# A change to a kernel

A Trainium2 kernel in raw Bass. Each change is traced through the code before it is run; then its result is given, and at the end why.

## The inputs

From the reference program:

~~~python
D_MODEL = 1024
BATCH = 1
SEQ = 1024
DEPTH = 2
GRID_W = 64
HEAD_DIM = 64
N_BRANCH = 4
BRANCH_W = 256
Q_BLOCK = 128
ROPE_THETA = 10000.0
EPS = 1e-6
NEG_INF = -1e30
MLA_HEADS = 4
MLA_Q_LORA = 256
MLA_KV_LORA = 128
MLA_NOPE = 64
MLA_ROPE = 32
MLA_V = 64
GQA_HEADS = 4
GQA_KV_HEADS = 2
DIL_PATTERNS = ((128, 1), (512, 4), (2048, 16))
DIL_GROUPS = 3
DIL_HEADS = 4
WIN_HEADS = 4
WIN_KV_HEADS = 2
WIN_HALF = 128
WIN_BLOCK = 128
T5_BUCKETS = 32
T5_MAX_DIST = 1024
T5_HEADS = DIL_GROUPS * DIL_HEADS + WIN_HEADS
IN_WIDTHS = (
    MLA_Q_LORA, MLA_KV_LORA, MLA_ROPE,
    GQA_HEADS * HEAD_DIM, GQA_KV_HEADS * HEAD_DIM, GQA_KV_HEADS * HEAD_DIM,
    DIL_GROUPS * DIL_HEADS * HEAD_DIM, DIL_GROUPS * DIL_HEADS * HEAD_DIM, DIL_GROUPS * DIL_HEADS * HEAD_DIM,
    WIN_HEADS * HEAD_DIM, WIN_KV_HEADS * HEAD_DIM, WIN_KV_HEADS * HEAD_DIM,
    N_BRANCH * BRANCH_W,
    N_BRANCH * D_MODEL,
)
IN_WIDTH = sum(IN_WIDTHS)
_drawn_inputs = setup_inputs
def setup_inputs(seed: int = 0) -> dict:
    key = jax.random.key(seed)
    ks = jax.random.split(key, 16)
    f32 = jnp.float32
    def nrm(k, shape, scale):
        return jax.random.normal(k, shape, f32) * scale
    def gain(k, shape):
        return 1.0 + 0.05 * jax.random.normal(k, shape, f32)
    return {
        "x": nrm(ks[0], (BATCH, SEQ, D_MODEL), 1.0),
        "norm_g": gain(ks[1], (DEPTH, D_MODEL)),
        "w_in": nrm(ks[2], (DEPTH, D_MODEL, IN_WIDTH), D_MODEL ** -0.5),
        "mla_q_norm_g": gain(ks[3], (DEPTH, MLA_Q_LORA)),
        "mla_kv_norm_g": gain(ks[4], (DEPTH, MLA_KV_LORA)),
        "w_mla_q_up": nrm(ks[5], (DEPTH, MLA_Q_LORA, MLA_HEADS * (MLA_NOPE + MLA_ROPE)), MLA_Q_LORA ** -0.5),
        "w_mla_kv_up": nrm(ks[6], (DEPTH, MLA_KV_LORA, MLA_HEADS * (MLA_NOPE + MLA_V)), MLA_KV_LORA ** -0.5),
        "gqa_q_norm_g": gain(ks[7], (DEPTH, HEAD_DIM)),
        "gqa_k_norm_g": gain(ks[8], (DEPTH, HEAD_DIM)),
        "win_sink": nrm(ks[9], (DEPTH, WIN_HEADS), 0.5),
        "t5_table": nrm(ks[10], (T5_BUCKETS, T5_HEADS), 0.2),
        "w_branch": nrm(ks[11], (DEPTH, N_BRANCH, BRANCH_W, D_MODEL), BRANCH_W ** -0.5),
        "w_out": nrm(ks[12], (DEPTH, D_MODEL, D_MODEL), D_MODEL ** -0.5),
        "final_norm_g": gain(ks[13], (D_MODEL,)),
    }
def setup_inputs(seed=0):
    import zlib
    import numpy as np
    out = dict(_drawn_inputs(seed))
    spreads = {}
    factors = {'norm_g': 6.371,
     'mla_q_norm_g': 8.0,
     'mla_kv_norm_g': 8.0,
     'gqa_q_norm_g': 8.0,
     'gqa_k_norm_g': 8.0,
     'win_sink': 8.0,
     't5_table': 4.069}
    for name, (base, spread) in spreads.items():
        noise = np.random.default_rng([zlib.crc32(name.encode()), seed]).standard_normal(out[name].shape)
        drawn = base * np.exp(spread * noise) if base else spread * noise
        out[name] = jnp.asarray(drawn.astype(out[name].dtype))
    for name, factor in factors.items():
        out[name] = (out[name] * factor).astype(out[name].dtype)
    return out
~~~

## The kernel

This version passes the check below. Parts that the changes do not touch are left out, as marked.

~~~python
from contextlib import ExitStack
import numpy as np
import concourse.bass as bass
from concourse import mybir
F32 = mybir.dt.float32
F32R = mybir.dt.float32r
ALU = mybir.AluOpType
ACT = mybir.ActivationFunctionType
AX = mybir.AxisListType
P = 128
S = 1024
D = 1024
# ... lines 13 to 17 left out
BW = 256
BC = BW // P
HD = 64
HEADS = 4
# ... lines 22 to 27 left out
B_OFF = A_W
C_OFF = B_OFF + 512
C_W = 768
D_OFF = C_OFF + 3 * C_W
GATE_OFF = D_OFF + 512
MERGE_OFF = GATE_OFF + NB * BW
# ... lines 34 to 54 left out
def shape_constants():
# ... lines 56 to 58 left out
    for kind, ((half, dilation), stride) in enumerate(zip(PATTERNS + ((WIN, 1),), STRIDES + (1,))):
        onehot[t5_bucket(off * stride), kind, np.arange(TOEP)] = 1.0
        seen = (off * stride % dilation == 0) & (np.abs(off * stride) <= half * dilation)
        mask[kind] = np.where(seen, 0.0, MASKED)
# ... lines 63 to 93 left out
def build(nc, x, norm_g, w_in, q_norm_g, kv_norm_g, w_q_up, w_kv_up, gqa_q_g, gqa_k_g, win_sink,
          t5_table, w_branch, w_out, final_g, c_onehot, c_mask, c_rope_a, c_rope_b, c_ident,
          out):
    with ExitStack() as ctx:
# ... lines 98 to 105 left out
        xres = nc.dram_tensor("xres", [S, D], F32, kind="Internal").ap()
        toep = nc.dram_tensor("toep", [T5_HEADS, P * TOEP], F32, kind="Internal").ap()
        dil_out = nc.dram_tensor("dil_out", [GROUPS, S, BC * 2 * REC], F32, kind="Internal").ap()
# ... lines 109 to 129 left out
        bv = rows_buf[:, 2 * BW:2 * BW + S].rearrange("p (t c) -> p t c", t=ST)
# ... lines 131 to 150 left out
        b_last = rows_buf[:, 2 * BW:2 * BW + 6 * HD]
        yn = rows_buf[:, 0:2 * BW].rearrange("p (b c) -> p b c", b=2)
# ... lines 153 to 210 left out
        ps = ctx.enter_context(nc.psum_tensor("ps", [P, 8, HALF], F32))
# ... lines 212 to 247 left out
        fill_ready = sem("fill_ready")
        fill_freed = sem("fill_freed")
# ... lines 250 to 253 left out
        t_freed_act = sem("t_freed_act")
# ... lines 255 to 260 left out
        stack_rest = sem("stack_rest")
# ... lines 262 to 276 left out
        yh_set = sem("yh_set")
# ... lines 278 to 289 left out
        layer_sems = raw_in + x_in + dil_stored + bias_in + [
            gates_done, gates_ahead, v_rest, pt_high, pair_ready, pair_emptied, w_hi, w_split, params_in,
            upw_in, x_sq, var_set, rstd_set, xn_set, xt_ready, xg_set, xh_set, xl_set, tok_used, tok_ready,
            tok_freed, fill_ready, fill_freed, silu_set, silu_done, t_ready, t_freed_dve, t_freed_act,
# ... lines 294 to 305 left out
        tiles = []
        def tile(parts, branch=None, source="in", kk=None):
            tiles.append((source, parts, branch, kk))
            return len(tiles) - 1
        tgroups = []
        t_counts = {"dve": 0, "act": 0}
        def tgroup(who):
            t_counts[who] += 1
            tgroups.append((who, t_counts[who]))
            return len(tgroups) - 1
        def wait_tbank(eng, g):
            if g >= 2:
                who, n = tgroups[g - 2]
                eng.wait_ge(t_freed_dve if who == "dve" else t_freed_act, n)
        units = []
        o_counts = {"dve": 0, "act": 0}
        def unit(q, k, bias, chunks, who, **more):
            s = len(units)
            w = 2 if bias is None else 1
            ring, size = (2, S) if bias is None else (4, HALF if "sink" in more else 2 * P)
# ... lines 326 to 331 left out
            if bias is None:
# ... lines 333 to 340 left out
        branches = []
        for n in range(NB):
# ... lines 343 to 345 left out
            def gate_tiles(n):
                return [tile([(GATE_OFF + n * BW + c * P, P, 0)]) for c in range(BC)]
            if n < 2:
                b["gate_tiles"] = gate_tiles(n)
            b["passes"] = []
            def merge_tiles(n):
                return [tile([(MERGE_OFF + n * D + c * P, P, 0)], branch=(n, c)) for c in range(KC)]
            if n == 0:
                t = []
                u0 = len(units)
                for st, h, e in ((a, b, c) for a in range(0, ST, 2) for b in range(HEADS) for c in range(2)):
                    unit(aqT[0:QA, h, (st + e) * P:(st + e + 1) * P], akT[0:QA, h, :], None,
                         plain_chunks(lambda j: va[:, j, h, :]), "dve", st=st + e, head=h)
                b["passes"].append(dict(tiles=t, units=(u0, len(units))))
            elif n == 1:
                t = []
                u0 = len(units)
                for st in range(ST):
                    for h in range(HEADS):
                        kv = h // 2
                        unit(bq_stack[:, h, st * P:(st + 1) * P], bk_stack[:, kv, 0, :], None,
                             plain_chunks(lambda j: vb[j][:, kv, :]), "dve", st=st, head=h,
                             k_rest=bk_stack[:, kv, 1, :])
                b["passes"].append(dict(tiles=t, units=(u0, len(units))))
            elif n == 2:
                for g, r in enumerate(STRIDES):
# ... lines 372 to 378 stand in the diff
                        else:
                            nq = L // P
                            windows = [(c, P * j - 64, P) for c in range(r) for j in range(1, nq)]
                            windows += [(c, 0, 64) for c in range(r)] + [(c, L - 64, 64) for c in range(r)]
                        place = {w[:2]: i for i, w in enumerate(windows)}
                        for i in range(8):
                            for e in range(2):
                                cols = slice(e * HD, (e + 1) * HD)
                                if L == P:
                                    k0, nk, b0 = i * P, P, 0
                                    chunks = [(P, 0, cv[hp][:, i, cols])]
                                else:
                                    c, j = divmod(i, L // P)
                                    lo, hi = max(0, j * P - 64), min(L, j * P + 192)
                                    k0, nk, b0 = c * L + lo, hi - lo, lo - (j * P - 64)
                                    chunks, at = [], lo
                                    while at < hi:
                                        m = 64 if at == 0 or at == L - 64 else P
                                        chunks.append((m, at - lo, cv[hp][0:m, place[(c, at)], cols]))
                                        at += m
                                at = min(k0, S - 2 * P)
                                unit(cq_stack[hp][:, e, i * P:(i + 1) * P], ck_stack[hp][e][:, 0, at:at + 2 * P],
                                     table_g[:, hp * 2 + e, b0:b0 + nk], chunks, "act",
                                     st=i, head=hp * 2 + e, e=e, g=g, hp=hp, seen=(k0 - at, nk),
                                     k_rest=ck_stack[hp][e][:, 1, at:at + 2 * P])
                        b["passes"].append(dict(tiles=t, units=(u0, len(units)), g=g, hp=hp, windows=windows))
            else:
# ... lines 406 to 419 left out
                b["passes"].append(dict(tiles=t, units=(u0, len(units)), windows=[(0, P * j, P) for j in range(ST)]))
# ... lines 421 to 423 left out
                b["gate_tiles"] = gate_tiles(n)
            if n == 3:
                branches[2]["merge_tiles"] = merge_tiles(2)
            if n != 2:
                b["merge_tiles"] = merge_tiles(n)
            b["span"] = b["passes"][0]["units"][0], b["passes"][-1]["units"][1]
            branches.append(b)
        branches[1]["tok_tiles"] = next_tok
        out_tiles = [tile([(c * HALF, HALF, 0)], source="out", kk=kk) for c in range(2) for kk in range(4)]
        def lags(u0):
            return (1, 2, 3) if units[u0]["ring"] == 2 else (2, 3, 4)
        PART = 10
        AHEAD = 4
        A_BANKS = [(st + 4) % ST for st in range(ST)]
        GATE_PART = 7
        PREP_PART = 9
# ... lines 440 to 446 stand in the diff
                part = [i for i in range(len(w)) if w[i][2] == rows]
                for i in range(0, len(part), 4):
                    p["v_groups"].append([None, part[i:i + 4], rows])
        def plan_units(u0, u1, y_by_tile, passes=()):
            y = []
            lt, lv, ly = lags(u0)
            for s in range(u0, u1 + ly):
                if u0 <= s - lt < u1:
                    u = units[s - lt]
                    for i in range(0, len(u["chunks"]), 4):
# ... lines 457 to 464 stand in the diff
        def dense_steps(b):
            u0, u1 = b["span"]
            tiles_at_once = 2 if b["n"] == 0 else 1
            for s in range(u0, u1 + 5):
                i = s - u0
                transposed = s - 1 if u0 <= s - 1 < u1 else None
                product = s - 2 if i >= 3 and i % 2 and s - 2 < u1 else None
                folded = s - 3 if i >= 4 and i % 2 == 0 and s - 3 < u1 else None
                tiles = tiles_at_once if i >= 8 and (i - 4) % (4 * tiles_at_once) == 0 else 0
                last = (i - 4) // 4
                yield s, s < u1, transposed, product, folded, range(last - tiles, last)
        def plan_dense(b):
            y = []
            for _, _, transposed, _, _, tiles in dense_steps(b):
                y += [tgroup("dve") for _ in tiles]
                if transposed is not None:
                    u = units[transposed]
                    u["groups"] = [(tgroup("dve"), u["chunks"][i:i + 4]) for i in range(0, ST, 4)]
            return y
        for b in branches:
            n = b["n"]
            if n == 0:
                b["prep"] = {}
                for s in range(ST + 3):
                    if s < ST:
                        b["prep"]["cq", s] = tgroup("dve")
                    if 0 <= s - 3:
                        b["prep"]["q", s - 3] = tgroup("act")
                        b["prep"]["k", s - 3] = tgroup("act")
            for p in b["passes"]:
# ... lines 495 to 502 stand in the diff
            if n == 0:
                prep_next = [(tgroup("dve"), tgroup("dve")) for _ in range(ST)]
        branches[1]["prep"] = prep_next
        def act_groups_before(g):
            return max([n for who, n in tgroups[:g] if who == "act"], default=0)
        fill_bank, fill_freed_at = [], []
        tile_used_at = {}
        merges = toks = silus = copies = rests = 0
        fill_kind, fill_copy = [], []
        for b in branches:
            n = b["n"]
            steps = b["passes"] + [b] if n >= 2 else [b] + b["passes"]
            start = len(fill_bank)
            for p in steps:
                tt = b["gate_tiles"] if p is b else p["tiles"]
                p["gate_fill" if p is b else "fill"] = len(fill_bank)
                for j, t in enumerate(tt):
                    for _ in range(2):
                        i = len(fill_bank) - start
                        if n == 3:
# ... lines 523 to 529 stand in the diff
                            fill_freed_at.append((silu_done, silus))
                        elif kind == "v":
                            copies += 1
                            fill_freed_at.append((fill_freed, copies))
                        else:
                            rests += 1
                            fill_freed_at.append((stack_rest, rests))
                        fill_copy.append((copies, rests, sum(x == "k" for x in fill_kind)))
                    tile_used_at[t] = fill_ready, len(fill_bank)
                if p is not b:
                    p["fill_end"] = len(fill_bank)
        for b in branches:
            for t in b["merge_tiles"]:
                merges += 2
                tile_used_at[t] = mg_ready, merges
        for i, group in enumerate((branches[0]["tok_tiles"], branches[1]["tok_tiles"], out_tiles[:4], out_tiles[4:])):
# ... lines 546 to 552 left out
        def stack_at(p, kind, j, e):
            if "g" in p:
                if kind == "q":
                    return cq_stack[p["hp"]][:, e, :], cq_stack[p["hp"]][:, e, :]
                return ck_stack[p["hp"]][e][:, 0, :], ck_stack[p["hp"]][e][:, 1, :]
            if kind == "q":
# ... lines 559 to 567 left out
        DIL_PER_SLOT = len(branches[2]["passes"]) * 8 // 4
        c_u0 = branches[2]["passes"][0]["units"][0]
        c_u1 = branches[2]["passes"][-1]["units"][1]
        pg_unit = [s for s, u in enumerate(units) if u["bias"] is not None for _ in u["groups"]]
        def loads_by(t):
            return sum(len(tiles[j][1]) + (tiles[j][2] is not None) for j in range(t % 2, t + 1, 2))
# ... lines 574 to 577 left out
        def _(sp):
# ... lines 579 to 591 left out
            with sp.Fori(0, DEPTH) as l:
# ... lines 593 to 603 left out
                def load_tile(t):
                    source, parts, branch, kk = tiles[t]
# ... lines 606 to 608 left out
                    for c0, w, at in parts:
                        if kk is not None:
# ... lines 611 to 615 left out
                    if branch is not None:
# ... lines 617 to 620 left out
                for t in branches[0]["tok_tiles"][:2]:
# ... lines 622 to 633 left out
                for t in branches[0]["tok_tiles"][2:]:
# ... lines 635 to 640 left out
                for b in branches[:2]:
                    for t in b["gate_tiles"] + (branches[1]["tok_tiles"] if b["n"] == 0 else []) + b["merge_tiles"]:
                        load_tile(t)
                dilated, windowed = branches[2:]
                dil_passes = dilated["passes"]
# ... lines 646 to 648 left out
                for i, p in enumerate(dil_passes):
# ... lines 650 to 652 left out
                    for t in p["tiles"]:
                        load_tile(t)
                windowed_tiles = windowed["passes"][0]["tiles"] + windowed["gate_tiles"]
# ... lines 656 to 682 left out
        def _(pe):
            pe.wait_ge(consts_in, 16 * 3)
            for h in range(T5_HEADS):
                kind = h // HEADS
# ... lines 687 to 690 left out
                picks = onehot_r[:, kind * TOEP:(kind + 1) * TOEP]
# ... lines 692 to 694 left out
            with pe.Fori(0, DEPTH) as l:
# ... lines 696 to 715 left out
                def wait_fill(f):
                    if fill_bank[f] in fill_bank[:f]:
                        before = f - 1 - fill_bank[:f][::-1].index(fill_bank[f])
                        pe.wait_ge(*fill_freed_at[before])
                def fill(f, t, half):
# ... lines 721 to 725 left out
                    toks = slice(half * HALF, (half + 1) * HALF)
                    w = (wh, wh, wl)[form][:, t % 2, k, :]
                    ah, al = act or (xh, xl)
                    x_part = (ah, al, ah)[form][:, k - ks[0], toks]
                    return pe.matmul(dst, w, x_part, start=m == 0, stop=m == 3 * len(ks) - 1)
                def fills_part(f0, tt, m0, m1):
                    for m in range(m0, min(m1, 2 * len(tt) * FILL_MMS)):
                        j, i = divmod(m, FILL_MMS)
                        t, f = tt[j // 2], f0 + j
                        if i == 0:
                            pe.wait_ge(w_split, t + 1)
                            wait_fill(f)
                        ins = one_product(ps[:, fill_bank[f], :], t, j % 2, i)
                        if i == FILL_MMS - 1:
                            inc(ins, fill_ready)
# ... lines 741 to 747 stand in the diff
                                           window_tokens(p["windows"][wi], STRIDES[p["g"]] if "g" in p else 1),
# ... lines 749 to 756 stand in the diff
                        h, i = divmod(m, mms)
                        t = branches[2]["merge_tiles"][h // 2]
                        count = 4 * KC + h
                        if i == 0:
                            pe.wait_ge(w_split, t + 1)
                            if h:
                                pe.wait_ge(sig_set, count)
                        if i == FILL_MMS and h:
                            pe.wait_ge(mg_done, count)
                        if i < FILL_MMS:
                            one_product(ps[:, 2, :], t, h % 2, i)
                        else:
                            ins = one_product(ps[:, 3, :], t, h % 2, i - FILL_MMS, range(KC, WSLOT), (yh, yl))
                            if i == mms - 1:
                                inc(ins, mg_ready)
# ... lines 772 to 792 left out
                tok_a = branches[0]["tok_tiles"]
# ... lines 794 to 808 left out
                def logits(s):
                    u = units[s]
                    for c in range(0, u["k"].shape[1], HALF):
# ... lines 812 to 814 left out
                        ins = pe.matmul(dst, u["q"], u["k"][:, c:c + w], start=True, stop=rest is None)
                        if rest is not None:
# ... lines 817 to 826 left out
                def values(s, u0):
# ... lines 828 to 833 left out
                    for g, chunks in u["groups"]:
                        who, count = tgroups[g]
                        pe.wait_ge(t_freed_dve if who == "dve" else t_freed_act, count)
# ... lines 837 to 846 left out
                def dense_attention(b):
                    y = iter(b["y"])
                    for s, begins, transposed, product, folded, tiles in dense_steps(b):
# ... lines 850 to 853 left out
                        for st in tiles:
# ... lines 855 to 857 left out
                        if product is not None:
# ... lines 859 to 861 left out
                            pe.wait_ge(t_freed_dve, tgroups[u["groups"][-1][0]][1])
# ... lines 863 to 866 left out
                        if folded is not None:
# ... lines 868 to 872 left out
                        if transposed is not None:
                            transposes(transposed)
                        if not begins and s - b["span"][1] < 4:
                            i = s - b["span"][1]
                            pe.wait_ge(exp_done, s if i == 0 else b["span"][1])
                            if b["n"] == 0:
                                pe.wait_ge(w_split, branches[1]["tok_tiles"][0] + 1)
                                tok_step(branches[1]["tok_tiles"][0], 0, i, i, HALF)
# ... lines 881 to 895 left out
                for b in branches:
                    n = b["n"]
                    p = b["passes"][0]
                    u0, u1 = b["span"]
# ... lines 900 to 902 left out
                    for i, t in enumerate(b["gate_tiles"] if n == 1 else []):
                        pe.wait_ge(w_split, t + 1)
                        for half in range(2):
                            pe.wait_ge(mg_done, merged - 3 + 2 * i + half)
                            fill(f + 2 * i + half, t, half)
                    if n == 3:
                        for j, t in enumerate(p["tiles"][:3]):
                            pe.wait_ge(w_split, t + 1)
                            for half in range(2):
                                fill(p["fill"] + 2 * j + half, t, half)
                        for st in range(ST):
                            pe.wait_ge(yn_set, st // 4 + 1)
                            y_transposes(branches[2]["y"][st], yc[:, st // 4, st % 4, :])
                    f = p["fill"]
                    for j, t in enumerate(p["tiles"]):
                        if n == 3 and j < 3:
                            continue
                        pe.wait_ge(w_split, t + 1)
                        for half in range(2):
# ... lines 922 to 930 stand in the diff
                            for half in range(2):
                                fill(b["gate_fill"] + 2 * i + half, t, half)
                            if i == 0:
                                for v in range(len(p["v_groups"])):
                                    value_transposes(p, v)
                        pe.wait_ge(silu_done, 4 * 2 * BC)
                    if n == 0:
                        pe.wait_ge(upw_in, 32)
                        for s in range(ST + 3):
                            fills_part(b["gate_fill"], b["gate_tiles"], PREP_PART * s, PREP_PART * (s + 1))
                            if s < ST:
                                g = b["prep"]["cq", s]
                                pe.wait_ge(cq_set, s + 1)
                                wait_tbank(pe, g)
                                for j in range(3):
                                    ins = pe.transpose(ps[:, 4 + g % 2, j * P:(j + 1) * P],
                                                       araw[:, s, j * P:(j + 1) * P], ident[:, :])
                                inc(ins, t_ready)
                            if 0 <= s - 1 < ST:
                                i = s - 1
                                pe.wait_ge(t_freed_dve, tgroups[b["prep"]["cq", i]][1])
# ... lines 952 to 971 left out
                    if n < 2:
                        if n == 0:
                            pe.wait_ge(t_freed_act, tgroups[b["prep"]["k", ST - 1]][1])
                        else:
                            pe.wait_ge(t_freed_dve, tgroups[b["prep"][ST - 1][1]][1])
                        pe.wait_ge(*fill_freed_at[p["fill_end"] - 1])
                    else:
                        wait_operands(p)
                        if n == 3:
                            pe.wait_ge(yl_set, 2 * 3)
                    if n < 2:
                        dense_attention(b)
                    y = iter(b["y"])
                    ring = units[u0]["ring"]
                    lt, lv, ly = lags(u0)
                    if n >= 2:
                        for s in range(u0, u1 + ly):
                            k, i = divmod(s - u0, 16)
                            if s < u1:
                                if n == 2 and k and i == 0:
                                    wait_operands(b["passes"][k])
                                if s - 2 >= u0:
# ... lines 994 to 1007 stand in the diff
                            if n == 3 and s < u1:
                                merge_part(15 * (s - u0), 15 * (s - u0 + 1))
                            if n == 3 and 0 <= s - u1 < 2:
                                pe.wait_ge(nm_set, u1)
                                merge_gate_ahead(b, s - u1)
                            if n != 2 and u0 <= s - ly < u1 and units[s - ly]["head"] == HEADS - 1:
                                v = units[s - ly]
                                pe.wait_ge(o_freed_dve, v["o_count"])
                                y_transposes(next(y), yn[:, v["st"] % 2, :])
                        for v in units[u1 - 2:u1]:
                            pe.wait_ge(o_freed_dve if v["who"] == "dve" else o_freed_act, v["o_count"])
                    if n == 2:
                        pe.wait_ge(nm_set, u1)
                        merged += 2 * KC
                        continue
                    if n == 3:
                        pe.wait_ge(mg_done, merged)
                    pe.wait_ge(exp_done, b["passes"][-1]["units"][1])
                    last_y = b["y"][-1]
                    pe.wait_ge(t_freed_dve, tgroups[last_y][1])
                    pe.wait_ge(t_freed_act, act_groups_before(last_y))
                    if n == 0:
                        tok_product(branches[1]["tok_tiles"], 512, lambda kk, st: None, tok_ready, ahead=4, kks_ahead=1)
                        pe.wait_ge(tok_freed, 2 * ST)
                        pe.wait_ge(v_rest, 2 * ST)
                    for i, t in enumerate(b["merge_tiles"]):
                        pe.wait_ge(w_split, t + 1)
                        for half in range(2):
# ... lines 1036 to 1047 left out
                            if n == 0 and i >= 4:
                                st = 2 * (i - 4) + half
                                pe.wait_ge(rope_set, ST + st + 1)
                                for g, heads in zip(branches[1]["prep"][st], (range(4), range(4, 6))):
# ... lines 1052 to 1071 left out
        def _(act):
# ... lines 1073 to 1081 left out
            with act.Fori(0, DEPTH) as l:
                inc = counts.inc
                chain = Chain(act, act_chain, counts)
                def empty_group(g, dst, src, scale=1.0):
                    act.wait_ge(t_ready, g + 1)
                    inc(act.activation(dst, src, ACT.Copy, scale=scale), t_freed_act)
# ... lines 1088 to 1097 left out
                def exps(s, u0):
# ... lines 1099 to 1101 left out
                    if u["bias"] is None:
# ... lines 1103 to 1112 left out
                    if u.get("sink"):
                        i = s - branches[3]["passes"][0]["units"][0]
# ... lines 1115 to 1117 left out
                def dilated_out(s):
# ... lines 1119 to 1126 left out
                    g, hp, st = u["g"], u["hp"], u["st"]
                    r = STRIDES[g]
                    dst = dil_out[g, :, hp * 2 * REC:(hp + 1) * 2 * REC].rearrange("(l c) f -> c l f", c=r)
# ... lines 1130 to 1135 left out
                def empty_fill(p, j, n):
                    f = p["fill"] + j
                    j, half = divmod(j, 2)
                    kind = fill_kind[f]
                    act.wait_ge(fill_ready, f + 1)
                    bank = ps[:, fill_bank[f], :]
                    if kind == "v":
                        inc(act.activation(vT[:, half * HALF:(half + 1) * HALF], bank, ACT.Copy), fill_freed)
                        return
                    place, seen = fill_tokens(p, half)
                    for e in range(2):
                        own = slice(e * HD, (e + 1) * HD)
                        high = stack_at(p, kind, j, e)[0]
                        inc(act.activation(place(high[own, :]), seen(bank[own, :]), ACT.Copy,
                                           scale=-SCALE if kind == "q" else 1.0), stack_high)
                    if kind == "k":
                        for e in range(2):
                            own, other = slice(e * HD, (e + 1) * HD), slice((1 - e) * HD, (2 - e) * HD)
                            high = stack_at(p, kind, j, e)[0]
                            ins = act.activation(place(high[other, :]), seen(bank[own, :]), ACT.Copy)
                        inc(ins, stack_twice)
                def empty_values(p, v, n):
                    g, idx, rows = p["v_groups"][v]
                    dst = cv[p["hp"]] if n == 2 else bv
                    empty_group(g, dst[0:rows, idx[0]:idx[0] + len(idx), :],
                                ps[0:rows, 4 + g % 2, 0:len(idx) * P].rearrange("p (t c) -> p t c", c=P))
# ... lines 1162 to 1175 left out
                    act.wait_ge(mg_done, 6 * KC + 2 * k + 2)
                    inc(act.activation(xh[:, k, :], acc_m[:, k, :], ACT.Copy), xh_set)
                def split_high(n):
                    act.wait_ge(t_freed_dve, tgroups[branches[n]["y"][-1]][1])
                    for half in range(2):
                        toks = slice(half * HALF, (half + 1) * HALF)
                        inc(act.activation(yh[:, :, toks], gs[:, :, toks], ACT.Copy), yh_set)
                merged = 0
                for b in branches:
                    n = b["n"]
                    if n in (1, 2):
                        act.wait_ge(mg_done, merged)
                    if n == 1:
                        for j in range(2 * BC):
                            silu_sigmoid(b, j)
                    p = b["passes"][0]
# ... lines 1192 to 1200 stand in the diff
                            empty_fill(p, j, n)
                        split_high(2)
                        for j in (6, 7):
                            empty_fill(p, j, n)
                        for j in range(2):
                            silu_sigmoid(b, j)
                        for v in range(len(p["v_groups"])):
                            empty_values(p, v, n)
                        for j in range(2, 2 * BC):
                            silu_sigmoid(b, j)
                    if n == 0:
                        for s in range(1, ST + 4):
                            for j in range(2 * BC):
                                if s == emptied_in(j, PREP_PART):
                                    silu_sigmoid(b, j)
                            if s - 1 < ST:
# ... lines 1217 to 1237 left out
                    u0, u1 = b["span"]
                    lt, lv, ly = lags(u0)
                    if n < 2:
                        for s, begins, transposed, product, _, _ in dense_steps(b):
                            if product is not None:
                                pair = product // 2
                                act.wait_ge(pair_ready, pair + 1)
                                if pair >= 2:
                                    act.wait_ge(pv_done, 2 * pair - 2)
                                inc(act.activation(pair_out[:, pair % 2, :], units[product]["product"], ACT.Copy),
                                    pair_emptied)
                            if transposed is not None:
                                for i, (g, _) in enumerate(units[transposed]["groups"]):
                                    act.wait_ge(t_ready, g + 1)
                                    e = transposed % 2
                                    inc(act.activation(pt_hi[:, 4 * i:4 * i + 4, e * P:(e + 1) * P],
                                                       ps[:, 4 + g % 2, :].rearrange("p (j t) -> p j t", t=P),
                                                       ACT.Copy), pt_high)
                            if begins:
                                exps(s, u0)
                    if n >= 2:
# ... lines 1259 to 1268 stand in the diff
                                        silu_sigmoid(b, j)
                            if n == 3 and s > u0 and (s - u0) % 2 == 0 and s - u0 <= 4 * KC:
                                h = (s - u0) // 2 - 1
                                merge_gate(4 * KC + h, 2, sig_mid[:, h % 2, :], 2)
                            if s < u1:
# ... lines 1274 to 1281 stand in the diff
                                        if pg >= 2:
# ... lines 1283 to 1288 stand in the diff
                            inc(act.activation(d_exp, d_arg, ACT.Exp), dil_exp)
                            if half == 0:
                                for j in range(2):
                                    empty_fill(branches[3]["passes"][0], j, 3)
                    if n == 2:
                        merged += 2 * KC
                        continue
                    split_high(n)
                    if n == 0:
                        for st in range(ST):
                            act.wait_ge(tok_ready, ST + st + 1)
                            act.activation(b_rows[st], ps[:, st, 0:BW + P], ACT.Copy)
                            inc(act.activation(vb[st][:, :, 0:HD], ps[:, st, BW + P:].rearrange("p (h c) -> p h c", h=2),
                                               ACT.Copy), tok_freed)
                    act.wait_ge(yl_set, 2 * (n + 1))
                    for i in range(2 * KC):
# ... lines 1305 to 1309 left out
                        if n == 0 and i >= KC:
                            st = i - KC
                            for g, high in zip(branches[1]["prep"][st], (bq_stack, bk_stack[:, :, 0, :])):
# ... lines 1313 to 1335 left out
        def _(dve):
# ... lines 1337 to 1344 left out
            for h in range(T5_HEADS):
                kind = h // HEADS
# ... lines 1347 to 1349 left out
                dve.tensor_tensor(toep_rows[h % len(toep_rows)], ps[:, h % 2, :], maskrow[:, kind * TOEP:(kind + 1) * TOEP],
# ... lines 1351 to 1355 left out
            with dve.Fori(0, DEPTH) as l:
# ... lines 1357 to 1389 left out
                def maxima(s, u0):
# ... lines 1391 to 1399 left out
                    if u["bias"] is None:
# ... lines 1401 to 1412 left out
                def outputs(s):
                    u = units[s]
                    dve.wait_ge(exp_done, s + 1)
                    if u.get("sink"):
                        i = s - branches[3]["passes"][0]["units"][0]
                        step(dve.tensor_tensor(ssum[:, s % U_MAX:s % U_MAX + 1], ssum[:, s % U_MAX:s % U_MAX + 1], esink[:, i:i + 1], ALU.add))
                    step(dve.reciprocal(rs[:, s % U_MAX:s % U_MAX + 1], ssum[:, s % U_MAX:s % U_MAX + 1]))
                    dve.wait_ge(pv_done, (s | 1) + 1 if u["bias"] is None else s + 1)
# ... lines 1421 to 1447 left out
                def stack_rests(p, f):
                    j, half = divmod(f - p["fill"], 2)
                    kind = fill_kind[f]
                    if kind == "v":
# ... lines 1452 to 1456 left out
                    if kind == "k":
                        dve.wait_ge(stack_twice, twice)
                    for e in range(2):
                        own, other = slice(e * HD, (e + 1) * HD), slice((1 - e) * HD, (2 - e) * HD)
                        high, rest = stack_at(p, kind, j, e)
                        dve.wait_ge(stack_high, base + e + 1)
                        if kind == "q":
# ... lines 1464 to 1483 left out
                for b in branches:
# ... lines 1485 to 1488 left out
                    if n == 0:
# ... lines 1490 to 1495 left out
                        for s in range(ST + 4):
# ... lines 1497 to 1507 left out
                            for j in range(2 * BC):
                                if s == emptied_in(j, PREP_PART):
# ... lines 1510 to 1537 left out
                    u0, u1 = b["span"]
# ... lines 1539 to 1541 left out
                    lt, lv, ly = lags(u0)
                    highs = 2 * u0
                    for s, begins, transposed, _, folded, tiles in dense_steps(b) if n < 2 else []:
                        for st in tiles:
# ... lines 1546 to 1548 left out
                        if transposed is not None:
# ... lines 1550 to 1558 left out
                        if folded is not None:
                            outputs(folded - 1)
                            outputs(folded)
                    if n == 2:
                        for f in range(b["passes"][0]["fill"], b["passes"][0]["fill_end"]):
                            stack_rests(b["passes"][0], f)
                    if n >= 2:
                        for s in range(u0, u1 + ly):
                            if n == 2 and s < u1 and (s - u0) % 32 == 0:
                                dve.wait_ge(bias_in[(s - u0) // 32], 16 * HEADS)
                            if s < u1:
                                maxima(s, u0)
                            if u0 <= s - lv < u1 and n != 2:
                                outputs(s - lv)
                            if u0 <= s - lt < u1:
                                for g, chunks in units[s - lt]["groups"]:
                                    if tgroups[g][0] == "dve":
# ... lines 1576 to 1588 left out
                            if n != 2 and u0 <= s - ly < u1 and units[s - ly]["head"] == HEADS - 1:
# ... lines 1590 to 1594 left out
                            if n == 2 and k + 1 < len(b["passes"]):
                                after = b["passes"][k + 1]
                                for j in range(2 * len(after["tiles"])):
                                    if i == emptied_in(j):
                                        stack_rests(after, after["fill"] + j)
                            if n == 2 and s >= u1 - 16:
                                for j in range(2 * BC):
                                    if s - (u1 - 16) == emptied_in(j, GATE_PART):
                                        silu(b, j)
                    if n == 2:
                        windowed = branches[3]["passes"][0]
                        for half in range(2):
# ... lines 1607 to 1634 left out
                            if half == 0:
                                for f in range(windowed["fill"], windowed["fill"] + 2):
# ... lines 1637 to 1639 left out
                        for f in range(windowed["fill"] + 2, windowed["fill"] + 6):
# ... lines 1641 to 1649 left out
                    if n == 0:
                        for st in range(ST):
                            dve.wait_ge(tok_freed, ST + st + 1)
                            inc(dve.tensor_tensor(vb[st][:, :, HD:], ps[:, st, BW + P:].rearrange("p (h c) -> p h c", h=2),
                                                  vb[st][:, :, 0:HD].bitcast(F32), ALU.subtract), v_rest)
                    for i in range(2 * KC):
# ... lines 1656 to 1666 left out
                        if n == 0 and c >= 4:
                            for st in (2 * (c - 4) + half,):
# ... lines 1669 to 1690 left out
                                if st >= 1:
                                    dve.wait_ge(t_ready, branches[1]["prep"][st - 1][1] + 1)
# ... lines 1693 to 1700 left out
                        if n == 0 and c >= 4:
                            st = i - KC
                            gq, gk = branches[1]["prep"][st]
# ... lines 1704 to 1733 left out
        def _(pool):
# ... lines 1735 to 1737 left out
            with pool.Fori(0, DEPTH) as l:
                inc = counts.inc
                highs = 0
                ahead_tiles = branches[1]["merge_tiles"][:2] + branches[3]["merge_tiles"][:1]
                def split(t):
                    nonlocal highs
                    source, parts, branch, kk = tiles[t]
                    w = sum(p[1] for p in parts)
                    pool.wait_ge(raw_in[t % 2], 16 * loads_by(t))
                    if kk is not None:
# ... lines 1748 to 1752 left out
                    else:
                        parts = [tuple(a[:, t % 2, 0:WSLOT if branch is not None else KC, 0:w] for a in (wraw, wh, wl))]
# ... lines 1755 to 1767 left out
                for t in range(len(tiles)):
                    split(t)
                    if t == branches[0]["gate_tiles"][0]:
                        power(0, 0, 2 * ST)
                    if t == branches[0]["merge_tiles"][4]:
# ... lines 1773 to 1795 left out
def kernel(**inputs):
# ... lines 1797 to 1801 left out
    for name, a in given + list(shape_constants().items()):
        arrays[f"in_{name}_dram"] = a
        args.append(nc.dram_tensor(f"in_{name}_dram", a.shape, mybir.dt.from_np(a.dtype), kind="ExternalInput").ap())
    args.append(nc.dram_tensor("out_0_dram", (1, S, D), F32, kind="ExternalOutput").ap())
# ... lines 1806 to 1808 left out
~~~

## The check

Each version is built for the chip and then run in the instruction-level simulator with its race detector on. The run must end, and the outputs must be finite and agree with the reference within bounds. A version can fail by a data race, a semaphore race, a deadlock, NaN or inf, wrong values, a read of memory that it has not written, or a refusal by the build. The simulator fills memory that was never written with NaN and refuses most reads of bytes that still belong to an earlier tile.

## Change 1, to the kernel above

~~~diff
--- before.py
+++ after.py
@@ -372,7 +372,7 @@
                     L = S // r
                     table_g = bias_mid if g == 1 else biasb
                     for hp in range(2):
-                        t = [tile([(C_OFF + w * C_W + g * BW + hp * P, P, 0)]) for w in (2, 0, 1)]
+                        t = [tile([(C_OFF + w * C_W + g * BW + hp * P, P, 0)]) for w in (1, 0, 2)]
                         u0 = len(units)
                         if L == P:
                             windows = [(c, 0, P) for c in range(r)]
@@ -440,7 +440,6 @@
         FILL_MMS = 3 * KC
         def emptied_in(j, part=PART):
             return (FILL_MMS * (j + 1) - 1) // part + 1
-        V_STEP = emptied_in(1) + 2
         def plan_values(p):
             w = p["windows"]
             for rows in (P, 64):
@@ -457,8 +456,8 @@
                         u["groups"].append((tgroup("dve"), u["chunks"][i:i + 4]))
                 if passes:
                     p, i = divmod(s - u0, 16)
-                    if p + 1 < len(passes) and 0 <= i - V_STEP < len(passes[p + 1]["v_groups"]):
-                        passes[p + 1]["v_groups"][i - V_STEP][0] = tgroup("act")
+                    if p < len(passes) and i < len(passes[p]["v_groups"]):
+                        passes[p]["v_groups"][i][0] = tgroup("act")
                 if y_by_tile and u0 <= s - ly < u1 and units[s - ly]["head"] == HEADS - 1:
                     y.append(tgroup("dve"))
             return y
@@ -495,8 +494,9 @@
                 p["v_groups"] = []
                 if n >= 2:
                     plan_values(p)
-            for v in b["passes"][0]["v_groups"]:
-                v[0] = tgroup("act")
+            if n == 3:
+                for v in b["passes"][0]["v_groups"]:
+                    v[0] = tgroup("act")
             b["y"] = plan_dense(b) if n < 2 else plan_units(*b["span"], n != 2, b["passes"] if n == 2 else ())
             if n == 2:
                 b["y"] = [tgroup("dve") for _ in range(ST)]
@@ -523,7 +523,7 @@
                             fill_bank.append((0, 1, 2, 3, 6, 7)[i % 6])
                         else:
                             fill_bank.append(i % 4 if n != 2 or p is steps[0] else 2 + i % 2)
-                        kind = "gate" if p is b else ("vqk"[j] if n == 2 else "kqqv"[j])
+                        kind = "gate" if p is b else ("kqv"[j] if n == 2 else "kqqv"[j])
                         fill_kind.append(kind)
                         if kind == "gate":
                             silus += 1
@@ -741,7 +741,7 @@
                 def value_transposes(p, v):
                     g, idx, rows = p["v_groups"][v]
                     if v == 0:
-                        pe.wait_ge(*fill_freed_at[p["fill"] + (1 if "g" in p else 7)])
+                        pe.wait_ge(*fill_freed_at[p["fill"] + (5 if "g" in p else 7)])
                     wait_tbank(pe, g)
                     for i, wi in enumerate(idx):
                         ins = pe.transpose(ps[0:rows, 4 + g % 2, i * P:(i + 1) * P],
@@ -749,8 +749,9 @@
                                            ident[:, :])
                     inc(ins, t_ready)
                 def wait_operands(p):
-                    pe.wait_ge(t_freed_act, tgroups[p["v_groups"][-1][0]][1])
-                    pe.wait_ge(*fill_freed_at[p["fill"] + 5])
+                    if "g" not in p:
+                        pe.wait_ge(t_freed_act, tgroups[p["v_groups"][-1][0]][1])
+                    pe.wait_ge(*fill_freed_at[p["fill"] + (3 if "g" in p else 5)])
                 def merge_part(m0, m1):
                     mms = 3 * WSLOT
                     for m in range(m0, m1):
@@ -922,9 +923,6 @@
                             if n == 2 and j < 2:
                                 pe.wait_ge(mg_done, merged - 3 + 2 * j + half)
                             fill(f + 2 * j + half, t, half)
-                        if n == 2 and j == 1:
-                            for v in range(len(p["v_groups"])):
-                                value_transposes(p, v)
                     if n == 3:
                         for i, t in enumerate(b["gate_tiles"]):
                             pe.wait_ge(w_split, t + 1)
@@ -994,14 +992,16 @@
                                     pe.wait_ge(nm_set, s - 1)
                                 logits(s)
                             if u0 <= s - lv < u1:
+                                if n == 2 and (s - lv - u0) % 16 == 0:
+                                    pe.wait_ge(t_freed_act, tgroups[b["passes"][(s - lv - u0) // 16]["v_groups"][-1][0]][1])
                                 values(s - lv, u0)
                             if u0 <= s - lt < u1:
                                 transposes(s - lt)
                             if n == 2 and s < u1:
+                                if i < len(b["passes"][k]["v_groups"]):
+                                    value_transposes(b["passes"][k], i)
                                 if k + 1 < len(b["passes"]):
                                     after = b["passes"][k + 1]
-                                    if 0 <= i - V_STEP < len(after["v_groups"]):
-                                        value_transposes(after, i - V_STEP)
                                     fills_part(after["fill"], after["tiles"], PART * i, PART * (i + 1))
                                 else:
                                     fills_part(b["gate_fill"], b["gate_tiles"], GATE_PART * i, GATE_PART * (i + 1))
@@ -1192,9 +1192,6 @@
                     if n == 2:
                         for j in range(2 * len(p["tiles"])):
                             empty_fill(p, j, n)
-                            if j == 3:
-                                for v in range(len(p["v_groups"])):
-                                    empty_values(p, v, n)
                     if n == 3:
                         act.wait_ge(yn_set, 2)
                         for j in range(2, 6):
@@ -1259,10 +1256,6 @@
                         for s in range(u0, u1 + lv):
                             k, i = divmod(s - u0, 16)
                             after = b["passes"][k + 1] if n == 2 and k + 1 < len(b["passes"]) else None
-                            if after:
-                                for j in range(2 * len(after["tiles"])):
-                                    if i == emptied_in(j):
-                                        empty_fill(after, j, n)
                             if n == 2 and k == len(b["passes"]) - 1:
                                 for j in range(2 * BC):
                                     if i == emptied_in(j, GATE_PART):
@@ -1274,8 +1267,8 @@
                                 exps(s, u0)
                             if u0 <= s - lv and n == 2:
                                 dilated_out(s - lv)
-                            if after and 0 <= i - V_STEP < len(after["v_groups"]):
-                                empty_values(after, i - V_STEP, n)
+                            if n == 2 and s < u1 and i < len(b["passes"][k]["v_groups"]):
+                                empty_values(b["passes"][k], i, n)
                             if u0 <= s - lt < u1:
                                 for g, chunks in units[s - lt]["groups"]:
                                     if tgroups[g][0] == "act":
@@ -1283,6 +1276,10 @@
                                             act.wait_ge(pv_done, pg_unit[pg - 2] + 1)
                                         empty_group(g, ptsb[:, pg % 2, :], ps[:, 4 + g % 2, :])
                                     pg += 1
+                            if after:
+                                for j in range(2 * len(after["tiles"])):
+                                    if i == emptied_in(j):
+                                        empty_fill(after, j, n)
                     if n == 2:
                         for half in range(2):
                             act.wait_ge(dil_diff, half + 1)
~~~

### Trace

1. The hunks in order.
 - Tile order per dilated pass: weights (2,0,1), i.e. v,q,k, become (1,0,2), i.e. k,q,v.
 - `V_STEP` is removed.
 - `plan_units`: a pass's value groups are now numbered in its own steps i = 0, 1, 2 instead of in the previous pass.
 - The upfront numbering of pass 0's value groups is now for n == 3 only.
 - `fill_kind`: "vqk" becomes "kqv".
 - `value_transposes` waits on fill +5 instead of +1.
 - `wait_operands`: for dilated passes the `t_freed_act` wait is dropped and the fill wait moves from +5 to +3.
 - PE: the upfront value transposes are removed; a wait is added before `values`; value transposes run in the pass itself.
 - ACT: `empty_values` follows the same move, and `empty_fill(after, ...)` moves from the start of a step to its end.
 - Touched: `vT`, `cv`, `cq_stack`, `ck_stack`, banks 0 to 5, `t_ready`, `t_freed_act`, `fill_freed`, `stack_rest`.

2. Kinds against columns. `C_OFF + w * C_W` with w = 1,0,2 and "kqv" must agree. The old pair was w = 2,0,1 with "vqk", so 0 is q, 1 is k and 2 is v. The new pair matches. `stack_at` ignores j for a pass with "g", so the moved tile index does not matter there. Fills 0,1 are k, 2,3 are q, 4,5 are v.

3. Are t-bank numbers still issued in order? The plan at step s appends the groups of unit s-2, then value group i. PE runs `transposes(s - lt)`, then `value_transposes(b["passes"][k], i)`. The orders agree, so `t_ready` reaches g+1 at the right instruction. The unit groups are `tgroup("dve")`, the value groups "act"; ACT empties only its own, in increasing order. With L = 128 there are 8 windows, so 2 groups; with L = 1024, 7 full windows and 2 half ones give 2+1 = 3; with L = 256, 4 full and 8 half give 1+2 = 3. Every group gets a number by i = 2.

4. Are the values ready when read? The ring is 4, so lags are (2,3,4). Unit 16k has its product at i = 3. The added test `(s - lv - u0) % 16 == 0` fires exactly there and waits for the last value group's `t_freed_act`. PE transposed that group no later than i = 2, and ACT empties it at that step. `cv[hp]` alternates by pass; its earlier readers are products of pass k-2, issued on PE before the transposes whose `t_ready` ACT awaits. The Trainium skill's PSUM page says matmuls start and complete in program order, so that reuse is ordered.

5. Is `vT` overwritten too soon? With `FILL_MMS` = 24 and PART = 10, `emptied_in(j)` for j = 0..5 is 3, 5, 8, 10, 12, 15. Pass k+1's v halves reach `vT` at steps 12 and 15 of pass k, behind `fill_ready` of matmuls that follow pass k's value transposes at i = 0..2. That closes it. Pass k's own first transpose waits on fill +5, the second v half.

6. Can moving `empty_fill` to the end of an ACT step deadlock? Take pass k, step 3. ACT does `exps`, then `dilated_out` of unit 0, which needs PE's step-3 product; that product needs value group 2, emptied by ACT at step 2. ACT then empties fill 0 and DVE makes its rest. PE first needs that bank for fill 2 at matmul 48, step 4, after issuing step 4's logits, product and transposes. No cycle shows. At step 15, fill 5 is emptied at the end; PE's step 0 of the next pass requires only q's rests before logits, then fill +5. It drains too.

7. The k stack is now written at steps 3 and 5 rather than 12 and 15. Is the same `hp` stack still read? Its readers are logits of pass k-1, which PE issued before the fills of pass k; `fill_ready` orders them. Closed.

8. The weakened wait. Formerly logits of a dilated pass began after `fill_freed_at[p["fill"] + 5]`, meaning every fill of the pass had been emptied. Now it is +3, a `stack_rest` count for the second q half. Which banks do fills 4 and 5 hold? For passes after the first, `2 + i % 2` gives banks 2 and 3. For the first, `i % 4 if n != 2 or p is steps[0]` gives banks 0,1,2,3,0,1. So the first pass's v halves sit in banks 0 and 1.

9. Which banks do dilated logits use? `w = 2 if bias is None else 1` gives a dilated unit one bank, and two units in turn take two banks. Lines 326 to 331, which fix the base, are left out. The dilated branch fills banks 2 and 3 while logits run, and 4 and 5 hold transposes, so 0,1 or 6,7 remain. Dense units need four adjacent banks (two units in turn, of 1024 columns each, use 4 banks in all) with 4,5 taken, which places them at 0 to 3; a shared base gives dilated logits banks 0 and 1. First dilated unit: 64 + 32 = 96, and 96 % 2 = 0, bank 0.

10. Run the start of n = 2. PE issues fills 0 to 5; fill 4 enters bank 0 after fill 0 is freed, fill 5 bank 1. `wait_operands(p)` then waits for DVE's rest of fill 3. That orders PE behind ACT's `empty_fill` of fill 3 and nothing later. At s = u0, `if s - 2 >= u0` is false, so no `nm_set` wait is printed, and `logits(s)` writes bank 0. ACT's `act.activation(vT[...], bank, ACT.Copy)` for fill 4 may not have finished, and PE holds no increment of it. The first wait on fill +5 is in `value_transposes(..., 0)`, after those logits and after `transposes` would run. At s = u0+1 logits write bank 1, but after step 0's `value_transposes` wait; so the exposed access is unit 96 against the read of fill 4.

11. Could anything else order it? Fill 5's bank wait is on fill 1. The new `t_freed_act` wait comes at i = 3. The removed pass-0 `value_transposes` waited on fill +1, but v was there then; the removed `t_freed_act` wait in `wait_operands` would have covered the copy, and it is gone as well. The left-out lines of `logits` could hold a wait, but none is printed for the first unit.

12. Weighing. Order, counts, values and stacks hold in steps 2 to 7. The dilated entry loses the only printed wait ordering ACT's read of bank 0 before the first logits. The read would usually finish during fill 5's 24 matmuls, so values could be right, yet nothing orders the pair. The same bank would be written by PE and read by ACT, a hazard the skill's PSUM page warns of. The forecast is a data race on bank 0, with the hidden base bank as the remaining doubt.

Verdict before the run: it fails with a data race (chance of passing: 24 in 100).

### Result

The version failed with a data race.

~~~text
PsumBankConflict: PSUM bank conflict (core 0): PE WRITE(ps) and the earlier Activation READ(ps) both use PSUM bank 0, partitions 0-31, and nothing orders them: the earlier instruction is Activation instruction #394 and engine PE is only synchronized with Activation instructions through #393.
Prior Instruction I-9872 : ACT Activation wait:S[fill_ready]>=13 out=[dt.float32@prob_set+1024:[[2048, 128], [1, 512]]] in=[dt.float32@ps_set:[[4096, 128], [1, 512]], 0, 1, 0] func=ActivationFunctionType.Copy  update:S[fill_freed]++1
Current Instruction I-4776 :  PE Matmult wait:S[stack_rest]>=4 out=[dt.float32@ps_set:[[4096, 128], [1, 256]]] in=[dt.float32r@gs_split_set:[[2048, 128], [1, 256]], dt.float32r@yh_set:[[2048, 128], [1, 128]]] start_tensor_calc=True stop_tensor_calc=False tile_size=(128, 128) tile_position=(0, 0) 
~~~

## Trying a fix

Step 10 found it. `fill_ready`>=13 is index 12, the first dilated pass's fill 4; its `vT` copy is Activation #394. `stack_rest`>=4 covers only fills 0 to 3, so PE knows #393. PE needs fill 5's `fill_freed` before that pass; later passes fill banks 2 and 3.

~~~diff
--- before.py
+++ after.py
@@ -976,4 +976,6 @@
                     else:
                         wait_operands(p)
+                        if n == 2:
+                            pe.wait_ge(*fill_freed_at[p["fill"] + 5])
                         if n == 3:
                             pe.wait_ge(yl_set, 2 * 3)
~~~

ACT copies fills 4 and 5 in order, so the wait on fill 5 closes the reads of banks 0 and 1. ACT empties all six fills before its unit loop, so no deadlock arises. Later passes keep the change's earlier start. The remaining risk is a second fault in the moved value transposes or in buffers sharing memory with `vT`; the printed order there holds, so a pass is likely. Chance of passing: 85 in 100.

The patched version passed the check.

The run confirms that PE's first dilated logits lacked an order after ACT's `vT` copies; the patched version was not run on a chip. The patch cures the fault. Waiting on fill +4 would cover the reported read; +5 also covers fill 5's read of bank 1, and gives up only the overlap of unit 64's logits with that copy, since `value_transposes` waits on +5 in the same step. That wait already puts fill 5's read of bank 1 before unit 65's logits, and unit 64 writes only bank 0, so the try's sentence "PE needs fill 5's `fill_freed` before that pass" is too strict: fill 4's is enough.

## Why change 1 failed

The rule is from the Trainium skill's PSUM page: two engines' accesses to one bank and quadrant need an order between them, by bank and not by address. A wait on q's last rest orders PE after the ACT work that this rest depends on, and after nothing that ACT does later.

In the passing kernel k came last and `wait_operands` waited on fill +5, so every fill of a dilated pass had been emptied before that pass's logits.

On a chip, overlap would raise `PSUM_COLLISION` and corrupt the read by the PSUM page, and early logits could replace v; how often is not run.

The trace in hindsight. The verdict was right. Steps 8 and 10 decided it: the first pass keeps v in banks 0 and 1, and the wait weakened to +3 stops short of it. Step 9 is false in "64 + 32 = 96": branches 0 and 1 have 32 units each, so u0 is 64, still bank 0, and step 10's "unit 96" is unit 64. Step 7 holds if "the fills of pass k" means those issued during pass k, which belong to the next pass. Step 11's "would have covered the copy" is true of order only: kept in `wait_operands` of the changed kernel, that wait would stand before the value transposes it depends on, and PE would hang. Step 9 guessed the base bank from left-out lines, and the message confirms bank 0. Step 11's doubt about an unseen wait is settled by the message. The patched version passed, so no second fault showed.

To carry over. When the order of fills changes and a wait on the last one is moved to an earlier one, check which PSUM banks the later fills still occupy and whether any later matmul writes one before a remaining wait covers its reader. Check the first pass separately where its bank rule differs.
